# A change to a kernel

A Trainium2 kernel in raw Bass. Each change is traced through the code before it is run; then its result is given, and at the end why.

## The inputs

From the reference program:

~~~python
D_MODEL = 1024
BATCH = 1
SEQ = 256
DEPTH = 1
N_HEADS = 8
N_KV_HEADS = 2
HEAD_DIM = 64
WINDOW = 128
BLOCK = 128
ATTN_Q = N_HEADS * HEAD_DIM
ATTN_KV = N_KV_HEADS * HEAD_DIM
N_BUCKETS = 32
MAX_EXACT = N_BUCKETS // 2
MAX_DISTANCE = 128
GM_WIDTH = 512
GM_GROUPS = 4
GM_GROUP_DIM = GM_WIDTH // GM_GROUPS
GM_CHUNK = 128
IN_WIDTH = ATTN_Q + 2 * ATTN_KV + 2 * GM_WIDTH + 2 * D_MODEL
N_GROUPS = 4
EXPERTS_PER_GROUP = 8
N_EXPERTS = N_GROUPS * EXPERTS_PER_GROUP
TOP_K = 2
D_EXPERT = 512
MOE_BLOCK = 128
EPS = 1e-6
NEG = -1e30
DEPTH_2 = 2
CHUNK = 64
CONV_CH = 512
CONV_WIDTH = 3
GLA_HEADS = 4
GLA_DK = 64
GLA_DV = 128
GLA_KW = GLA_HEADS * GLA_DK
GLA_VW = GLA_HEADS * GLA_DV
GATE_RANK = 16
GATE_NORMALIZER = 16.0
GATE_LOG_MIN = -1.0
MIX_WIDTH = CONV_CH + GLA_VW
IN_WIDTH_2 = 3 * CONV_CH + 2 * GLA_KW + 2 * GLA_VW + GATE_RANK
D_FF = 2816
N_EXPERTS_2 = 8
D_FF_EXPERT = 2816
N_DENSE = (DEPTH_2 + 1) // 2
N_MOE = DEPTH_2 // 2
LN_EPS = 1e-5
RMS_EPS = 1e-6
def setup_inputs(seed=0):
    out = dict(first_inputs(seed))
    for name, value in second_inputs(seed + 1).items():
        if name != "x":
            out[name + "_2"] = value
    return out
def setup_inputs(seed=0):
    import zlib
    import numpy as np
    out = dict(_drawn_inputs(seed))
    spreads = {}
    factors = {'sinks': 4.456,
     'gm_ln_g': 3.038,
     'gm_ln_b': 2.764,
     'b_router_g': 8.0,
     'b_router_e': 3.885,
     'gk_b_2': 7.548,
     'gla_norm_w_2': 5.591}
    for name, (base, spread) in spreads.items():
        noise = np.random.default_rng([zlib.crc32(name.encode()), seed]).standard_normal(out[name].shape)
        drawn = base * np.exp(spread * noise) if base else spread * noise
        out[name] = jnp.asarray(drawn.astype(out[name].dtype))
    for name, factor in factors.items():
        out[name] = (out[name] * factor).astype(out[name].dtype)
    return out
~~~

## The kernel

This version passes the check below. Parts that the changes do not touch are left out, as marked.

~~~python
from contextlib import ExitStack
import math
import numpy as np
import concourse.bass as bass
from concourse import mybir
F32 = mybir.dt.float32
I32 = mybir.dt.int32
ALU = mybir.AluOpType
ACT = mybir.ActivationFunctionType
AX = mybir.AxisListType.X
P = 128
D = 1024
KD = D // P
T = 256
TT = T // P
SLOTS = 4
# ... lines 17 to 22 stand in the diff
BUCKETS, MAX_EXACT, MAX_DISTANCE = 32, 16, 128
NEG = -1e30
RMS_EPS = 1e-6
# ... lines 26 to 37 left out
GH, DK, DV, CK = 4, 64, 128, 64
GK_DIV, GK_MIN = 16.0, -1.0
ALPHA = 4.0 ** 0.25
SH1, SC1, G1, SH2, SC2, G2 = range(6)
# ... lines 42 to 52 left out
class Ring:
# ... lines 54 to 60 left out
    def loop(self, n, body):
        base, loads = self.seq, list(self.loads)
        per = 3 * 16 * (body // SLOTS)
        self.seq += n * body
        self.loads = [v + per * n for v in self.loads]
        def at(r, j):
            s = j % SLOTS
            return s, r * per + (loads[s] + 48 * (j // SLOTS + 1)), r * body + (base + j - SLOTS + 1)
        return at
def build(nc, a, out):
    with ExitStack() as ctx:
        def sb(name, shape, dt=F32):
            return ctx.enter_context(nc.sbuf_tensor(name, shape, dt))
        def sem(name):
            return ctx.enter_context(nc.semaphore(name))
        ring = sb("ring", [P, SLOTS, SLOT])
# ... lines 77 to 83 stand in the diff
        ident = sb("ident", [P, P])
        triu = sb("triu", [P, P])
        chunk_triu = sb("chunk_triu", [P, P])
        chunk_tril = sb("chunk_tril", [P, P])
        colA = sb("colA", [P, 104])
        colB = sb("colB", [P, 96])
        csT = sb("csT", [P, 2, KD])
        modT = sb("modT", [P, 3, 48])
# ... lines 92 to 98 left out
        relD = sb("relD", [P, BUCKETS * HEADS])
        starts = sb("starts", [P, BUCKETS + 1])
        sinkB = sb("sinkB", [P, HEADS])
        stat = sb("stat", [P, 128])
# ... lines 103 to 108 left out
        chosen_by = sb("chosen_by", [P, TT, NE1])
        fits = sb("fits", [P, 2], I32)
# ... lines 111 to 116 stand in the diff
        def view(start, *shape):
            n = int(np.prod(shape))
            v = arena[:, start:start + n]
            if len(shape) == 2:
                v = v.rearrange("p (a b) -> p a b", a=shape[0])
            if len(shape) == 3:
                v = v.rearrange("p (a b c) -> p a b c", a=shape[0], b=shape[1])
            return v
        bias = view(0, HEADS, 384)
        pT = view(0, 6, CH)
        prob = view(3072, 6, CH)
# ... lines 128 to 131 left out
        gv = view(7680, TT, 512)
        guT = view(8704, 4, T)
# ... lines 134 to 143 stand in the diff
        wsT = view(5120, 4, P)
        bsB = view(5632, 4, P)
# ... lines 146 to 177 left out
        ps = ctx.enter_context(nc.psum_tensor("ps", [P, 8, CH], F32))
# ... lines 179 to 184 left out
        ada_full, ada_step, row_copied, mod_full = (
            sem(s) for s in ("ada_full", "ada_step", "row_copied", "mod_full"))
        got_x, got_vec, got_pos, got_spatial, got_router, got_rows = (
            sem(s) for s in ("got_x", "got_vec", "got_pos", "got_spatial", "got_router", "got_rows"))
        got_layer, got_gains = sem("got_layer"), sem("got_gains")
        stored = sem("stored")
        consts_step, first_consts, bias_started, consts_ready = (
            sem(s) for s in ("consts_step", "first_consts", "bias_started", "consts_ready"))
        dist_ready, bias_pool, pool_step = sem("dist_ready"), sem("bias_pool"), sem("pool_step")
# ... lines 194 to 199 left out
        H = {s: c.sem for s, c in S.items()}
        silu_c, exps_done, sink_exp, gk_e, gk_l, router_exp = (
            sem(s) for s in ("silu_c", "exps_done", "sink_exp", "gk_e", "gk_l", "router_exp"))
# ... lines 203 to 205 left out
        def slot(s, kt, cols):
            return ring[:, s, 0:kt * cols].rearrange("p (k n) -> p k n", k=kt)
# ... lines 208 to 221 left out
        def _(sp):
            r = Ring()
            def load(parts):
# ... lines 225 to 227 left out
                at = 0
# ... lines 229 to 251 left out
            def load_experts(gate, up, down, ne, body_e, units, ada=None):
                body = body_e * units
                at = r.loop(ne // body_e, body)
# ... lines 255 to 279 left out
            sp.dma_start(slot(s, KD, 768)[:, :, 512:640], chunk_k(w, SK, SV)).then_inc(ring_full[s], 16)
            sp.dma_start(slot(s, KD, 768)[:, :, 640:768], chunk_k(w, SV, SGU)).then_inc(ring_full[s], 16)
# ... lines 282 to 303 left out
        def _(pool):
            n = [0]
            def const(ins, wait=True):
                n[0] += 1
                ins.then_inc(consts_step, 1)
                if wait:
                    pool.wait_ge(consts_step, n[0])
            const(pool.memset(ident[:, :], 0.0))
            const(pool.affine_select(out=ident[:, :], in_=ident[:, :], compare_op=ALU.not_equal, fill=1.0, base=0,
                                     pattern=[[-1, P]], channel_multiplier=1), wait=False)
            const(pool.memset(ones[:, :], 1.0), wait=False)
# ... lines 315 to 334 stand in the diff
            pool.dma_start(rowB[:, 0, 512:1024], a["gm_ln_b"][0].partition_broadcast(P)).then_inc(got_rows, 16)
            const(pool.memset(chunk_triu[:, :], 1.0))
            const(pool.affine_select(out=chunk_triu[:, :], in_=chunk_triu[:, :], compare_op=ALU.is_ge, fill=0.0,
                                     base=0, pattern=[[1, P]], channel_multiplier=-1))
            const(pool.memset(chunk_triu[0:CK, CK:P], 0.0))
            const(pool.memset(chunk_tril[:, :], 1.0))
            const(pool.affine_select(out=chunk_tril[:, :], in_=chunk_tril[:, :], compare_op=ALU.is_ge, fill=0.0,
# ... lines 342 to 350 stand in the diff
            pool.memset(stat[:, 127:128], 1.0).then_inc(consts_ready, 1)
            pool.wait_ge(dist_ready, 1)
# ... lines 353 to 368 stand in the diff
            used = 2
            for layer in range(2):
                for one, two in ((a["ln1_g_2"][layer], a["ln1_b_2"][layer]),
                                 (a["ln2_g_2"][layer], a["ln2_b_2"][layer])):
                    pool.wait_ge(H["rows_used"], used)
                    for i, v in enumerate((one, two)):
                        pool.dma_start(rowB[:, i, :], v.partition_broadcast(P)).then_inc(got_rows, 16)
                    used += 1
        @block.scalar
        def _(act):
# ... lines 379 to 391 left out
            ws = prob[:, 0, :].rearrange("p (g s) -> p g s", g=4)
            load(ws, a["gm_w_s"][0].rearrange("g t s -> t g s"), got_spatial)
# ... lines 394 to 399 stand in the diff
            load(w_router[:, :, 4:36], a["w_router_e"][0].rearrange("(k p) n -> p k n", p=P), got_router)
            load(w_router2[:, :, :], a["router_w_2"][0].rearrange("(k p) n -> p k n", p=P), got_router)
# ... lines 402 to 408 left out
            na = [0]
            def group():
# ... lines 411 to 419 stand in the diff
                    for j in range(4):
                        ins = act.activation(hT[:, 4 + j, t * P:(t + 1) * P], ps[:, bank, j * P:(j + 1) * P],
                                             ACT.Identity, scale=scale_col[:, 4 + j:5 + j], bias=shift[:, 4 + j:5 + j])
                    ins.then_inc(a_free, 1)
            def sec(s, m=0):
                return modT[:, m, s * KD:(s + 1) * KD]
# ... lines 426 to 432 stand in the diff
                bank = group()
                act.activation(guT[:, 2 * g:2 * g + 2, :], ps[:, bank, :].rearrange("p (a b) -> p a b", a=2),
# ... lines 435 to 446 left out
            for g in range(6):
# ... lines 448 to 450 left out
                for i in range(nh):
                    w = CH // nh
                    ins = act.activation(prob[:, g, i * w:(i + 1) * w], prob[:, g, i * w:(i + 1) * w], ACT.Exp,
                                         bias=stat[:, 16 + st + i:17 + st + i], accum_out=stat[:, 32 + st + i:33 + st + i])
# ... lines 455 to 490 left out
            for layer in range(2):
                transposed(shift_col)
                for t in range(TT):
                    bank = group()
                    act.activation(sg_tok[:, t, :], ps[:, bank, :], ACT.Silu).then_inc(a_free, 1)
# ... lines 496 to 526 left out
        def _(dve):
            nv, nf = [0], [0]
            def step(ins, name="dve_step", wait=True):
                c = S[name]
                c.n += 1
                ins.then_inc(c.sem, 1)
                if wait:
                    dve.wait_ge(c.sem, c.n)
                return ins
            def group():
                nf[0] += 1
                dve.wait_ge(v_full, nf[0])
                nv[0] += 1
                return (nv[0] - 1) % 4
            def freed(ins):
                ins.then_inc(v_free, 1)
            def freed_wait(ins):
                ins.then_inc(v_free, 1)
                dve.wait_ge(v_free, nv[0])
            def bank2(b):
# ... lines 547 to 552 stand in the diff
            step(dve.tensor_scalar(hi_r, posrow, 16, None, ALU.arith_shift_right))
            step(dve.tensor_scalar(lo_r, posrow, 65535, None, ALU.bitwise_and))
            ci = stat[:, 0:4].bitcast(I32)
            step(dve.tensor_scalar(ci[:, 0:2], poscol[:, :], 16, None, ALU.arith_shift_right))
            step(dve.tensor_scalar(ci[:, 2:4], poscol[:, :], 65535, None, ALU.bitwise_and))
            step(dve.tensor_copy(stat[:, 4:8], ci))
            step(dve.tensor_copy(posf[:, 2, :], hi_r))
            step(dve.tensor_copy(posf[:, 3, :], lo_r))
# ... lines 561 to 585 stand in the diff
            EARLY = 5
# ... lines 587 to 594 stand in the diff
                        bk = r_ * 4 + (4 * lo + i)
                        m, other = ((mask_v, mask_w), (mask_w, mask_v))[i % 2]
                        dve.wait_ge(H["dve_step"], r_ * 8 + (base + 2 * i))
# ... lines 598 to 605 stand in the diff
            rows_got = 0
            def rstd(dst, src, mul, eps):
# ... lines 608 to 617 left out
            def rms(dst):
                for t in range(TT):
                    step(dve.tensor_tensor_reduce(out=tok[:, t, :], in0=x[:, t, :], in1=x[:, t, :], scale=1.0,
                                                  scalar=0.0, op0=ALU.mult, op1=ALU.add, accum_out=stat[:, 80 + t:81 + t]))
                rstd(stat[:, 82:84], stat[:, 80:82], 1.0 / D, RMS_EPS)
                for t in range(TT):
                    ins = dve.tensor_scalar(dst[:, t, :], x[:, t, :], stat[:, 82 + t:83 + t], None, ALU.mult)
                return ins
            def transposed(scale, shift):
                for t in range(TT):
# ... lines 628 to 631 left out
                    freed(ins)
                dve.wait_ge(v_free, nv[0])
# ... lines 634 to 644 stand in the diff
            freed_wait(dve.tensor_copy(colC[:, :, :], ps[:, b, 0:5 * KD].rearrange("p (a b) -> p a b", a=5)))
# ... lines 646 to 652 stand in the diff
            b = group()
            freed(dve.tensor_copy(kT, ps[:, b, 0:T]))
            b = group()
            freed(dve.tensor_copy(v_tok, ps[:, b, 0:T].rearrange("p (a b) -> p a b", a=2)))
            dve.wait_ge(v_free, nv[0])
            step(dve.memset(stat[:, 123:124], 0.0), "qkv_ready", wait=False)
# ... lines 659 to 670 left out
                step(dve.tensor_tensor(scale_col[:, :], scale_col[:, :], gain, ALU.mult), "tokens_normed")
                transposed(scale_col, shift_col)
            def layer_norm(w, v, eps):
                m = w // 512
                for t in range(TT):
                    for i in range(m):
                        at = 84 + 12 * t + 6 * i
# ... lines 678 to 685 left out
                for t in range(TT):
                    step(dve.tensor_scalar(v[:, t, :], v[:, t, :], stat[:, 108 + 2 * t:109 + 2 * t],
                                           stat[:, 82 + t:83 + t], ALU.subtract, ALU.mult))
# ... lines 689 to 692 left out
            layer_norm(512, gv, RMS_EPS)
            affine(gv, rowB[:, 0, 0:512], rowB[:, 0, 512:1024])
# ... lines 695 to 700 stand in the diff
                step(dve.tensor_tensor(tok[:, t, 0:512].rearrange("p (a b) -> p a b", a=4), bank4(b), bsB[:, :, :], ALU.add))
                freed(dve.tensor_tensor(guT[:, :, t * P:(t + 1) * P], guT[:, :, t * P:(t + 1) * P],
                                        tok[:, t, 0:512].rearrange("p (a b) -> p a b", a=4), ALU.mult))
            dve.wait_ge(v_free, nv[0])
            step(dve.memset(stat[:, 125:126], 0.0), "yb_ready", wait=False)
            dve.wait_ge(bias_pool, 1)
            for g in range(6):
                nh = 4 if g < 2 else 2
                w = CH // nh
# ... lines 710 to 714 left out
                freed_wait(dve.scalar_tensor_tensor(out=pg, in0=ps[:, b, :].rearrange("p (a b) -> p a b", a=nh),
# ... lines 716 to 720 left out
            for blk in range(2):
                ins = dve.tensor_tensor(stat[:, 48 + 8 * blk:56 + 8 * blk], sinkB[:, :],
# ... lines 723 to 731 left out
            for g in range(6):
# ... lines 733 to 735 left out
                step(dve.tensor_tensor(pg, pg, stat[:, 32 + st:32 + st + nh].unsqueeze(2)
                                       .to_broadcast([P, nh, CH // nh]), ALU.mult), "probs_ready", wait=False)
            for g in range(6):
                b = group()
                freed_wait(dve.tensor_copy(pT[:, g, :], ps[:, b, :]))
                step(dve.memset(stat[:, 126:127], 0.0), "pT_ready", wait=False)
# ... lines 742 to 745 left out
            step(dve.memset(stat[:, 120:121], 0.0), "ya_ready", wait=False)
            for g in range(4):
                b = group()
                freed_wait(dve.tensor_tensor(gaT[:, 2 * g:2 * g + 2, :], gaT[:, 2 * g:2 * g + 2, :], bank2(b), ALU.mult))
                ins = dve.tensor_tensor(gaT[:, 2 * g:2 * g + 2, :], gaT[:, 2 * g:2 * g + 2, :],
                                        gbT[:, 2 * g:2 * g + 2, :], ALU.add)
                step(ins, "merged_ready")
            def gated_sum(g, keep, cuts, a_groups=None):
                for i, (c0, c1) in enumerate(cuts):
                    for t in range(TT):
# ... lines 756 to 766 left out
                        freed_wait(dve.tensor_tensor(tok[:, t, c0:c1], ps[:, b, 0:c1 - c0], gB[:, g, c0:c1], ALU.mult))
# ... lines 768 to 770 left out
            step(rms(tok), "tokens_normed", wait=False)
# ... lines 772 to 785 left out
            freed_wait(dve.tensor_tensor(logits, ps[:, b, 0:72].rearrange("p (a b) -> p a b", a=2),
# ... lines 787 to 829 left out
            def slots(layer, ne, cap, extra):
                step(dve.tensor_scalar(chosen_by[:, :, 0:ne], combine[:, :, 0:ne], 0.0, None, ALU.is_gt),
                     "chosen_ready")
                step(dve.memset(tok[:, :, :], 0.0), wait=False)
                step(dve.memset(y_slot, 0.0), wait=False)
                step(dve.memset(pickT, 0.0), wait=False)
                b = group()
                step(dve.memset(slot_of[:, :, ne:ne + extra], -1.0), wait=False)
# ... lines 838 to 842 left out
                freed_wait(dve.tensor_reduce(stat[:, 112:113], ps[:, b, 2 * ne:3 * ne], AX, ALU.max))
# ... lines 844 to 849 left out
            def ada_sums(i):
                dve.wait_ge(ada_full, i * 16 + 16)
                for k in range(KD):
                    if k == 0:
                        ins = dve.tensor_scalar(ada_part, ada_w[:, 0, :], csT[:, 1, 0:1], None, ALU.mult)
                    else:
                        ins = dve.scalar_tensor_tensor(out=ada_part, in0=ada_w[:, k, :], scalar=csT[:, 1, k:k + 1],
# ... lines 857 to 863 left out
            def unit(q, u, j, e, last, weight, seq, first):
# ... lines 865 to 870 left out
                if last:
                    dve.wait_ge(ring_free, seq + 1)
                    for t in range(TT):
                        for half in range(2):
# ... lines 875 to 877 left out
                            else:
                                ins = dve.scalar_tensor_tensor(out=dst, in0=ps[:, 2 * t + half, :], scalar=weight(t),
# ... lines 880 to 893 left out
            def experts_slots(q, n, body_e, units, seq, cap, epg, with_ada):
# ... lines 895 to 917 left out
                def combined(i, k):
                    for c in range(4):
                        t, half = c // 2, c % 2
# ... lines 921 to 965 left out
            def gated_ffn(keep):
                for t in range(TT):
                    step(dve.tensor_tensor(tok[:, t, :], tok[:, t, :], gB[:, 1, :], ALU.mult))
                    step(dve.scalar_tensor_tensor(out=x[:, t, :], in0=x[:, t, :], scalar=keep, in1=tok[:, t, :],
                                                  op0=ALU.mult, op1=ALU.add))
            gated_ffn(1.0)
            rms(x)
            step(dve.memset(stat[:, 126:127], 0.0))
            dve.wait_ge(v_free, nv[0])
            for layer in range(2):
                if layer == 0:
# ... lines 977 to 982 stand in the diff
                dve.wait_ge(a_free, A_DECAYS[layer] - 4)
                affine(x, rowB[:, 0, :], None if layer == 0 else rowB[:, 1, :])
                step(dve.memset(stat[:, 121:122], 0.0), "rows_used")
                for g in range(2):
                    b = group()
                    freed(dve.tensor_copy(cbT[:, 2 * g:2 * g + 2, :], bank2(b)))
                for g in range(2):
                    b = group()
                    freed_wait(dve.tensor_copy(ccT[:, 2 * g:2 * g + 2, :], bank2(b)))
                step(dve.memset(zT[:, :, 0:2], 0.0))
                for g in range(2):
                    b = group()
                    freed_wait(dve.tensor_tensor(zT[:, 2 * g:2 * g + 2, 2:T + 2], ccT[:, 2 * g:2 * g + 2, :], bank2(b), ALU.mult))
                for dst in (q2T, k2T, k_tok):
                    b = group()
                    freed_wait(dve.tensor_copy(dst, bank2(b)))
                for t in range(TT):
                    b = group()
                    freed_wait(dve.tensor_copy(v2[:, t, :], ps[:, b, :]))
                b = group()
                freed_wait(dve.tensor_copy(glT, ps[0:16, b, 0:T]))
                step(dve.memset(stat[:, 124:125], 0.0), "glow_ready", wait=False)
                b = group()
                dve.wait_ge(got_layer, 48 * (layer + 1))
                freed_wait(dve.tensor_tensor(gk, bank2(b), gkbB[:, :].unsqueeze(1).to_broadcast([P, 2, T]), ALU.add))
# ... lines 1008 to 1014 left out
                for tap in range(3):
                    for c in range(4):
# ... lines 1017 to 1020 left out
                        else:
                            ins = dve.scalar_tensor_tensor(out=conv[:, c, :], in0=src, scalar=w, in1=conv[:, c, :],
# ... lines 1023 to 1026 left out
                step(dve.scalar_tensor_tensor(out=q2T, in0=q2T, scalar=DK ** -0.5, in1=ebT, op0=ALU.mult, op1=ALU.mult),
                     wait=False)
                step(dve.tensor_tensor(k2T, k2T, enbT, ALU.mult), wait=False)
                step(dve.tensor_tensor(k_tok, k_tok, er, ALU.mult), "gla_in")
                for par in range(2):
                    b = group()
                    freed_wait(dve.tensor_tensor(scT[:, par, :, :], bank4(b),
                                                 chunk_triu[:, :].unsqueeze(1).to_broadcast([P, 4, P]), ALU.mult))
                step(dve.memset(stat[:, 125:126], 0.0), "gla_scores", wait=False)
                sg8 = sg_tok.rearrange("p t (a v) -> p (t a) v", v=DV)
                step(dve.tensor_tensor(sg8, sg8,
                                       glnB[:, :].unsqueeze(1).to_broadcast([P, TT * GH, DV]), ALU.mult), wait=False)
                for c in range(3):
                    b = group()
                    if c == 0:
                        freed_wait(dve.tensor_copy(state[:, 0, :, :], ps[:, b, 0:2 * DV].rearrange("p (a b) -> p a b", a=2)))
                    else:
                        for f in range(2):
                            ins = dve.scalar_tensor_tensor(out=state[:, c, f, :], in0=state[:, c - 1, f, :],
                                                           scalar=ebT[:, f, c * CK + CK - 1:c * CK + CK],
                                                           in1=ps[:, b, f * DV:(f + 1) * DV], op0=ALU.mult, op1=ALU.add)
                        freed_wait(ins)
                step(dve.memset(stat[:, 126:127], 0.0), "states_ready", wait=False)
                for par in range(2):
                    b = group()
                    freed_wait(dve.tensor_copy(
# ... lines 1053 to 1060 left out
                for t in range(TT):
                    step(dve.tensor_tensor(o8[:, GH * t:GH * t + GH, :], o8[:, GH * t:GH * t + GH, :],
                                           stat[:, 8 + GH * t:8 + GH * t + GH].unsqueeze(2).to_broadcast([P, GH, DV]),
                                           ALU.mult), "o_normed", wait=False)
                step(dve.memset(stat[:, 121:122], 0.0), "layer_used")
                for t in range(TT):
                    b = group()
                    freed_wait(dve.tensor_copy(ygT[:, :, t * P:(t + 1) * P], bank4(b)))
                step(dve.memset(stat[:, 120:121], 0.0), "ya_ready", wait=False)
# ... lines 1070 to 1081 left out
                    step(dve.tensor_scalar(scale_col[:, :], sec(SC2, 2), 1.0, None, ALU.add), "tokens_normed")
# ... lines 1083 to 1090 left out
                else:
                    b = group()
                    freed_wait(dve.tensor_copy(r2(0, 8), ps[:, b, 0:16].rearrange("p (a b) -> p a b", a=2)))
                    m1, m2 = rt[:, 310:312], rt[:, 312:314]
                    top2(r2(0, 8), r2(160, 8), r2(176, 8), r2(192, 8), m1, m2, sc2)
                    step(dve.tensor_tensor(rt[:, 16:18], m2, m1, ALU.subtract), wait=False)
# ... lines 1097 to 1114 left out
        def _(pe):
# ... lines 1116 to 1118 left out
            def mm(*args, **kw):
                ins = pe.matmul(*args, **kw)
                if owed[0]:
                    ins.then_inc(ring_free, 1)
                    owed[0] = False
                    return None
                return ins
# ... lines 1126 to 1149 left out
            def transposes(src, n, rows_, bank, rid=P):
                for j in range(n):
                    last = tr(ps[0:P, bank, j * rows_:(j + 1) * rows_], src(j), ident[0:rid, 0:rid])
                return last
            pe.wait_ge(first_consts, 1)
            pe.wait_ge(got_vec, 112)
            pe.transpose(ps[:, gv_(), 0:104], vecA, ident[0:104, 0:104]).then_inc(v_full, 1)
            pe.transpose(ps[:, gv_(), 0:96], vecB, ident[0:96, 0:96]).then_inc(v_full, 1)
            pe.wait_ge(got_spatial, 32)
            for t in range(2):
                transposes(lambda j: prob[:, 0, (2 * t + j) * P:(2 * t + j + 1) * P], 2, P, gv_()).then_inc(v_full, 1)
# ... lines 1161 to 1178 stand in the diff
                    columns(3).then_inc(mod_full, 1)
# ... lines 1180 to 1192 stand in the diff
                    for half, (bank, full) in enumerate(((gv_(), v_full), (ga_(), a_full))):
                        transposes(lambda j: src[:, t, (4 * half + j) * P:(4 * half + j + 1) * P], 4, P, bank)\
# ... lines 1195 to 1198 left out
            def feature_major(w, rhs, tiles, bank, cols=lambda f: f * P, kt=KD, m=P):
                for i, f in enumerate(tiles):
                    for k in range(kt):
                        last = mm(ps[0:m, bank, i * T:(i + 1) * T], w[:, k, cols(f):cols(f) + m], rhs(k),
# ... lines 1203 to 1215 left out
            pe.wait_ge(got_gains, 80)
            pe.transpose(ps[:, gv_(), 0:5 * KD], vecC, ident[0:5 * KD, 0:5 * KD]).then_inc(v_full, 1)
# ... lines 1218 to 1224 stand in the diff
                feature_major(w, h_rhs, (2 * g, 2 * g + 1), gv_()).then_inc(v_full, 1)
            feature_major(w, h_rhs, (4,), gv_()).then_inc(v_full, 1)
            bank = gv_()
            token_major(h_lhs, w, 0, 640, 768, bank)
            token_major(h_lhs, w, 1, 640, 768, bank, at=P).then_inc(v_full, 1)
            free()
            pe.wait_ge(H["mod_read"], 1)
            s = take()
            for g in range(2):
                feature_major(slot(s, KD, CH), h_rhs, (2 * g, 2 * g + 1), ga_()).then_inc(a_full, 1)
            free()
            s = take()
            for t in range(TT):
                token_major(h_lhs, slot(s, KD, CH), t, 0, CH, ga_()).then_inc(a_full, 1)
            free()
            for c in range(4):
                s = take()
# ... lines 1242 to 1247 stand in the diff
                for g in range(4):
                    last = mm(ps[:, bank, g * P:(g + 1) * P], gv[:, t, g * P:(g + 1) * P], wsT[:, g, :],
# ... lines 1250 to 1252 left out
            for g in range(6):
# ... lines 1254 to 1256 left out
                for i in range(nh):
                    hd = h0 + i
                    base, j = HD * (hd // GROUP_HEADS), hd % GROUP_HEADS
# ... lines 1260 to 1265 left out
            for g in range(4):
                feature_major(slot(s, 4, D), lambda k: guT[:, k, :], (2 * g, 2 * g + 1), gv_(), kt=4).then_inc(v_full, 1)
# ... lines 1268 to 1271 left out
            for blk in range(2):
                pe.wait_ge(H["pT_ready"], 2 + 4 * blk)
                bank = gv_()
                for hd in range(HEADS):
                    base, kv = HD * (hd % 2), hd // GROUP_HEADS
# ... lines 1277 to 1280 left out
                    else:
                        for kt in range(2):
                            at = (2 * (hd % 2) + kt) * P
# ... lines 1284 to 1300 left out
            pe.wait_ge(H["tokens_normed"], 2)
# ... lines 1302 to 1349 left out
            def experts_slots(q, at, n, body_e, units, cap, epg, with_ada):
# ... lines 1351 to 1365 left out
                def combine_(i, k, done, first=False):
                    pe.wait_ge(q["y_free"], done)
                    for c in range(4):
                        t, half = c // 2, c % 2
# ... lines 1370 to 1423 left out
            def experts(layer, q, n, body_e, units, cap, epg, with_ada):
                at = r.loop(n, body_e * units)
# ... lines 1426 to 1450 left out
            for layer in range(2):
                pe.wait_ge(H["tokens_normed"], 3 + 2 * layer)
# ... lines 1453 to 1455 left out
                for c in range(3):
                    s = take()
                    for g in range(2):
                        feature_major(slot(s, KD, CH), h_rhs, (2 * g, 2 * g + 1), gv_()).then_inc(v_full, 1)
# ... lines 1460 to 1497 left out
                for par in range(2):
                    base, bank = DK * par, gv_()
                    for t in range(TT):
                        for f in range(2):
                            at = (2 * t + f) * P
# ... lines 1503 to 1515 left out
                for par in range(2):
                    base, bank = DK * par, gv_()
                    for t in range(TT):
                        for f in range(2):
                            at = (2 * t + f) * P
                            hd = 2 * f + par
# ... lines 1522 to 1562 left out
                if layer == 0:
# ... lines 1564 to 1566 left out
                    prev = None
                    for j in range(U2):
# ... lines 1569 to 1572 left out
                        prev = s
# ... lines 1574 to 1600 left out
~~~

## The check

Each version is built for the chip and then run in the instruction-level simulator with its race detector on. The run must end, and the outputs must be finite and agree with the reference within bounds. A version can fail by a data race, a semaphore race, a deadlock, NaN or inf, wrong values, a read of memory that it has not written, or a refusal by the build. The simulator fills memory that was never written with NaN and refuses most reads of bytes that still belong to an earlier tile.

## Change 1, to the kernel above

~~~diff
--- before.py
+++ after.py
@@ -17,6 +17,7 @@
 FU = 256
 SLOT = 3 * FU * KD
 CH = 512
+ROW2 = 32
 HEADS, HD, GROUP_HEADS = 8, 64, 4
 POOL_HEADS = (6, 7)
 ATTN_SCALE = HD ** -0.5
@@ -77,7 +78,6 @@
         x = sb("x", [P, TT, D])
         hT = sb("hT", [P, KD, T])
         tok = sb("tok", [P, TT, D])
-        colsB = sb("colsB", [P, KD, P])
         gB = sb("gB", [P, 2, D])
         rowB = sb("rowB", [P, 2, D])
         arena = sb("arena", [P, 13824])
@@ -111,6 +111,7 @@
         iota = sb("iota", [P, SL])
         ones = sb("ones", [P, P])
         strict = sb("strict", [P, P])
+        band_mask = sb("band_mask", [P, 2, P])
         gkw2 = sb("gkw2", [16, T])
         gkbB = sb("gkbB", [P, T])
         glnB = sb("glnB", [P, DV])
@@ -134,10 +135,12 @@
         gaT = view(9728, KD, T)
         gbT = view(11776, KD, T)
         dist = view(3584, 384)
-        mask_v = view(3968, 384)
-        mask_w = rowB[:, 1, 0:384]
-        pool_add = (view(4352, 384), view(4736, 384))
-        ada_row = view(7680, 2, CH)
+        dist_lo = view(3968, 384)
+        near = dist[:, 0:2 * P]
+        mask_v = view(3968, 2 * P)
+        mask_w = rowB[:, 1, 0:2 * P]
+        pool_add = (view(4352, 2 * P), view(4736, 2 * P))
+        ada_row = view(7680, 2, CH // 2)
         posf = view(10880, 4, T)
         posrow = view(11904, T).bitcast(I32)
         relB = view(12160, BUCKETS * HEADS)
@@ -315,20 +318,21 @@
             const(pool.memset(triu[:, :], 1.0))
             const(pool.affine_select(out=triu[:, :], in_=triu[:, :], compare_op=ALU.is_ge, fill=0.0, base=0,
                                      pattern=[[1, P]], channel_multiplier=-1))
+            const(pool.memset(strict[:, :], 1.0))
+            const(pool.affine_select(out=strict[:, :], in_=strict[:, :], compare_op=ALU.is_ge, fill=0.0, base=-1,
+                                     pattern=[[1, P]], channel_multiplier=-1))
             pool.memset(stat[:, 117:118], 1.0).then_inc(first_consts, 1)
             const(pool.iota(starts[:, 0:MAX_EXACT], [[1, MAX_EXACT]], base=0, channel_multiplier=0,
                             allow_small_or_imprecise_dtypes=True))
             const(pool.memset(starts[:, 0:1], -3e38), wait=False)
             for b, s in enumerate(bucket_starts()[MAX_EXACT - 1:] + [3e38]):
                 const(pool.memset(starts[:, b + MAX_EXACT:b + MAX_EXACT + 1], s), wait=False)
-            const(pool.memset(bias[:, :, :], 0.0))
-            for h in range(HEADS):
-                for part in range(3):
-                    lo = part * P
-                    sign, base = (-1, 0) if part != 1 else (1, -1)
-                    const(pool.affine_select(out=bias[:, h, lo:lo + P], in_=bias[:, h, lo:lo + P],
-                                             compare_op=ALU.is_ge, fill=NEG, base=base,
-                                             pattern=[[sign, P]], channel_multiplier=-sign), wait=False)
+            const(pool.memset(bias[:, :, :], 0.0), wait=False)
+            const(pool.memset(band_mask[:, :, :], 0.0))
+            for part, (sign, base) in enumerate(((-1, 0), (1, -1))):
+                const(pool.affine_select(out=band_mask[:, part, :], in_=band_mask[:, part, :],
+                                         compare_op=ALU.is_ge, fill=NEG, base=base,
+                                         pattern=[[sign, P]], channel_multiplier=-sign), wait=False)
             pool.wait_ge(consts_step, n[0])
             pool.memset(stat[:, 118:119], 1.0).then_inc(bias_started, 1)
             pool.dma_start(rowB[:, 0, 0:512], a["gm_ln_g"][0].partition_broadcast(P)).then_inc(got_rows, 16)
@@ -342,9 +346,6 @@
                                      base=-1, pattern=[[-1, P]], channel_multiplier=1))
             const(pool.memset(chunk_tril[CK:P, 0:CK], 0.0))
             const(pool.iota(iota[:, :], [[1, SL]], base=0, channel_multiplier=0, allow_small_or_imprecise_dtypes=True))
-            const(pool.memset(strict[:, :], 1.0))
-            const(pool.affine_select(out=strict[:, :], in_=strict[:, :], compare_op=ALU.is_ge, fill=0.0, base=-1,
-                                     pattern=[[1, P]], channel_multiplier=-1))
             for i in range(8):
                 const(pool.memset(rev[:, i:i + 1], float(8 - i)), wait=False)
             pool.wait_ge(consts_step, n[0])
@@ -353,16 +354,25 @@
             k = 0
             for b in range(BUCKETS):
                 for i, h in enumerate(POOL_HEADS):
-                    ins = pool.tensor_scalar(pool_add[i], dist, starts[:, b:b + 1],
+                    ins = pool.tensor_scalar(pool_add[i], near, starts[:, b:b + 1],
                                              relD[:, b * HEADS + h:b * HEADS + h + 1], ALU.is_ge, ALU.mult)
                 ins.then_inc(pool_step, 1)
                 k += 1
                 pool.wait_ge(pool_step, k)
                 for i, h in enumerate(POOL_HEADS):
-                    ins = pool.tensor_tensor(bias[:, h, :], bias[:, h, :], pool_add[i], ALU.add)
+                    ins = pool.tensor_tensor(bias[:, h, 0:2 * P], bias[:, h, 0:2 * P], pool_add[i], ALU.add)
                 ins.then_inc(pool_step, 1)
                 k += 1
                 pool.wait_ge(pool_step, k)
+            for h in POOL_HEADS:
+                ins = pool.tensor_tensor(bias[:, h, 2 * P:3 * P], bias[:, h, P:2 * P], band_mask[:, 0, :], ALU.add)
+            ins.then_inc(pool_step, 1)
+            pool.wait_ge(pool_step, k + 1)
+            for h in POOL_HEADS:
+                ins = pool.tensor_tensor(bias[:, h, 0:2 * P].rearrange("p (a b) -> p a b", a=2),
+                                         bias[:, h, 0:2 * P].rearrange("p (a b) -> p a b", a=2), band_mask[:, :, :], ALU.add)
+            ins.then_inc(pool_step, 1)
+            pool.wait_ge(pool_step, k + 2)
             pool.memset(stat[:, 119:120], 0.0).then_inc(bias_pool, 1)
             pool.wait_ge(H["rows_used"], 1)
             pool.dma_start(rowB[:, 0, :], a["final_g"].partition_broadcast(P)).then_inc(got_rows, 16)
@@ -394,6 +404,9 @@
             load(bsB[:, :, :], a["gm_b_s"][0].rearrange("g t -> (g t)").partition_broadcast(P)
                  .rearrange("p (g t) -> p g t", g=4), got_spatial)
             load(x[:, :, :], a["x"][0].rearrange("(t p) d -> p t d", p=P), got_x)
+            act.wait_ge(H["cols_ready"], 1)
+            act.activation(csT[:, 0, :], colA[:, 48:56], ACT.Silu)
+            act.activation(csT[:, 1, :], colA[:, 72:80], ACT.Silu).then_inc(silu_c, 1)
             for i, v in enumerate((a["final_g"], a["ln1_g_2"][0], a["ln1_b_2"][0], a["ln2_g_2"][0], a["ln2_b_2"][0])):
                 load(vecC[i * KD:(i + 1) * KD, :], v.rearrange("(r p) -> r p", p=P), got_gains)
             load(w_router[:, :, 0:4], a["w_router_g"][0].rearrange("(k p) n -> p k n", p=P), got_router)
@@ -411,9 +424,6 @@
                 act.wait_ge(a_full, na[0] + 1)
                 na[0] += 1
                 return 4 + (na[0] - 1) % 4
-            act.wait_ge(H["cols_ready"], 1)
-            act.activation(csT[:, 0, :], colA[:, 48:56], ACT.Silu)
-            act.activation(csT[:, 1, :], colA[:, 72:80], ACT.Silu).then_inc(silu_c, 1)
             def transposed(shift):
                 for t in range(TT):
                     bank = group()
@@ -426,7 +436,9 @@
             with act.Fori(0, 3) as h:
                 for c in range(4):
                     act.wait_ge(ring_free, h * 4 + (c + 1))
-                    act.activation(ada_row[0:1, c % 2, :], ps[0:1, 4 + c % 2, :], ACT.Copy).then_inc(row_copied, 1)
+                    act.activation(ada_row[0:1, c % 2, :], ps[0:1, 4 + c % 2, 0:CH // 2], ACT.Copy)
+                    act.activation(ada_row[ROW2:ROW2 + 1, c % 2, :], ps[ROW2:ROW2 + 1, 4 + c % 2, 0:CH // 2], ACT.Copy)\
+                       .then_inc(row_copied, 1)
             act.wait_ge(H["scale_ready"], 1)
             transposed(sec(SH1))
             for g in range(2):
@@ -547,6 +559,11 @@
                 return ps[:, b, :].rearrange("p (a b) -> p a b", a=2)
             def bank4(b):
                 return ps[:, b, :].rearrange("p (a b) -> p a b", a=4)
+            b = group()
+            freed(dve.tensor_copy(colA[:, :], ps[:, b, 0:104]))
+            b = group()
+            freed_wait(dve.tensor_copy(colB[:, :], ps[:, b, 0:96]))
+            step(dve.tensor_copy(stat[:, 120:121], colA[:, 0:1]), "cols_ready")
             dve.wait_ge(got_pos, 64)
             posi = posf[:, 0:2, :].bitcast(I32)
             hi_r, lo_r = posi[:, 0, :], posi[:, 1, :]
@@ -561,25 +578,23 @@
             for t, (lo, w) in enumerate(((0, P), (P, T))):
                 step(dve.tensor_scalar(dist[:, lo:lo + w], posf[:, 2, 0:w], stat[:, 4 + t:5 + t], -65536.0,
                                        ALU.subtract, ALU.mult))
-                step(dve.tensor_scalar(mask_v[:, lo:lo + w], posf[:, 3, 0:w], stat[:, 6 + t:7 + t], -1.0,
+                step(dve.tensor_scalar(dist_lo[:, lo:lo + w], posf[:, 3, 0:w], stat[:, 6 + t:7 + t], -1.0,
                                        ALU.subtract, ALU.mult))
             step(dve.tensor_copy(relD[:, 0:HEADS], relB[:, 0:HEADS]), wait=False)
             step(dve.tensor_tensor(relD[:, HEADS:], relB[:, HEADS:], relB[:, 0:(BUCKETS - 1) * HEADS], ALU.subtract))
-            dve.tensor_tensor(dist, dist, mask_v, ALU.add).then_inc(dist_ready, 1)
+            step(dve.tensor_tensor(dist, dist, dist_lo, ALU.add))
+            dve.wait_ge(first_consts, 1)
+            prev, cur = dist[:, P:2 * P], dist[:, 2 * P:3 * P]
+            step(dve.tensor_tensor(prev, prev, strict[:, :], ALU.mult), wait=False)
+            step(dve.scalar_tensor_tensor(out=cur, in0=strict[:, :], scalar=1.0, in1=cur, op0=ALU.subtract, op1=ALU.mult))
+            dve.tensor_tensor(prev, prev, cur, ALU.subtract).then_inc(dist_ready, 1)
             dve.wait_ge(dist_ready, 1)
-            b = group()
-            freed(dve.tensor_copy(colA[:, :], ps[:, b, 0:104]))
-            b = group()
-            freed_wait(dve.tensor_copy(colB[:, :], ps[:, b, 0:96]))
-            step(dve.tensor_copy(stat[:, 120:121], colA[:, 0:1]), "cols_ready")
             for t in range(2):
                 b = group()
                 freed_wait(dve.tensor_tensor(wsT[:, 2 * t:2 * t + 2, :], ps[:, b, 0:256].rearrange("p (a b) -> p a b", a=2),
                                              triu[:, :].unsqueeze(1).to_broadcast([P, 2, P]), ALU.mult))
             def gates(m, one):
-                for g, s in enumerate((G1, G2)):
-                    step(dve.tensor_copy(colsB[:, :, :], sec(s, m).unsqueeze(2).to_broadcast([P, KD, P])),
-                         "gate_cols", wait=False)
+                for g in range(2):
                     for half in range(2):
                         b = group()
                         freed_wait(dve.tensor_scalar(gB[:, g, half * CH:(half + 1) * CH], ps[:, b, :], one, None, ALU.add))
@@ -587,8 +602,8 @@
             def relative_bias(lo, hi):
                 base = S["dve_step"].n
                 def mask(bk, m):
-                    dve.tensor_scalar(m, dist, starts[:, bass.ds(bk, 1)], None, ALU.is_ge).then_inc(H["dve_step"], 1)
-                dve.tensor_scalar(mask_v, dist, starts[:, 4 * lo:4 * lo + 1], None, ALU.is_ge).then_inc(H["dve_step"], 1)
+                    dve.tensor_scalar(m, near, starts[:, bass.ds(bk, 1)], None, ALU.is_ge).then_inc(H["dve_step"], 1)
+                dve.tensor_scalar(mask_v, near, starts[:, 4 * lo:4 * lo + 1], None, ALU.is_ge).then_inc(H["dve_step"], 1)
                 base += 1
                 with dve.Fori(0, hi - lo) as r_:
                     for i in range(4):
@@ -598,8 +613,8 @@
                         mask(bk + 1, other)
                         for hd in range(6):
                             ins = dve.scalar_tensor_tensor(
-                                out=bias[:, hd, :], in0=m, scalar=relD[:, bass.ds(bk * HEADS + hd, 1)],
-                                in1=bias[:, hd, :], op0=ALU.mult, op1=ALU.add)
+                                out=bias[:, hd, 0:2 * P], in0=m, scalar=relD[:, bass.ds(bk * HEADS + hd, 1)],
+                                in1=bias[:, hd, 0:2 * P], op0=ALU.mult, op1=ALU.add)
                         ins.then_inc(H["dve_step"], 1)
                 S["dve_step"].n = base + 8 * (hi - lo)
                 dve.wait_ge(H["dve_step"], S["dve_step"].n)
@@ -634,11 +649,11 @@
                 step(dve.memset(stat[:, 122:123], 0.0), "hT_ready", wait=False)
             def sec(s, m=0):
                 return modT[:, m, s * KD:(s + 1) * KD]
+            dve.wait_ge(got_x, 16)
+            step(rms(tok), "tokens_normed", wait=False)
             dve.wait_ge(bias_started, 1)
             dve.wait_ge(consts_ready, 1)
             relative_bias(0, EARLY)
-            dve.wait_ge(got_x, 16)
-            step(rms(tok), "tokens_normed", wait=False)
             dve.wait_ge(mod_full, 3)
             step(dve.tensor_tensor(modT[:, 0, :], ps[:, 7, 0:48], colA[:, 0:48], ALU.add), "mod_read")
             b = group()
@@ -646,7 +661,6 @@
             step(dve.scalar_tensor_tensor(out=scale_col[:, :], in0=sec(SC1), scalar=1.0, in1=colA[:, 56:64],
                                           op0=ALU.add, op1=ALU.mult), "scale_ready")
             transposed(scale_col, sec(SH1))
-            gates(0, 0.0)
             for g in range(2):
                 b = group()
                 freed(dve.tensor_copy(qT[:, 2 * g:2 * g + 2, :], bank2(b)))
@@ -695,6 +709,12 @@
             step(dve.memset(stat[:, 124:125], 0.0), "vn_ready")
             step(dve.memset(stat[:, 121:122], 0.0), "rows_used")
             relative_bias(EARLY + 1, 8)
+            step(dve.tensor_tensor(bias[:, 0:6, 2 * P:3 * P], bias[:, 0:6, P:2 * P],
+                                   band_mask[:, 0:1, :].to_broadcast([P, 6, P]), ALU.add))
+            step(dve.tensor_tensor(bias[:, 0:6, 0:2 * P], bias[:, 0:6, 0:2 * P],
+                                   band_mask[:, :, :].rearrange("p a b -> p (a b)").unsqueeze(1).to_broadcast([P, 6, 2 * P]),
+                                   ALU.add))
+            gates(0, 0.0)
             dve.wait_ge(got_spatial, 32)
             for t in range(TT):
                 b = group()
@@ -977,6 +997,7 @@
                     modulate(colC[:, 0, :], None, SC1, SH1, 1)
                 else:
                     modulate(colC[:, 3, :], colC[:, 4, :], SC1, SH1, 2)
+                step(dve.memset(stat[:, 123:124], 0.0), "gate_cols", wait=False)
                 gates(layer + 1, 1.0)
                 rows_got += 16 if layer == 0 else 32
                 dve.wait_ge(got_rows, rows_got)
@@ -1161,18 +1182,21 @@
             def ada():
                 pe.wait_ge(silu_c, 1)
                 assert r.seq == 0
-                with pe.Fori(0, 3) as h:
-                    def columns(c):
+                for h in range(3):
+                    def columns(c, h=h):
                         pe.wait_ge(row_copied, h * 4 + (c + 1))
                         for f in range(4):
-                            last = mm(ps[:, 7, bass.ds(h * 16 + (4 * c + f), 1)],
-                                      ada_row[0:1, c % 2, f * P:(f + 1) * P], ones[0:1, 0:1], start=True, stop=True)
+                            row, at = ROW2 * (f // 2), (f % 2) * P
+                            last = mm(ps[:, 7, h * 16 + 4 * c + f:h * 16 + 4 * c + f + 1],
+                                      ada_row[row:row + 1, c % 2, at:at + P], ones[row:row + 1, 0:1], start=True, stop=True)
                         return last
                     for c in range(4):
                         pe.wait_ge(ring_full[c], h * 16 + 16)
                         for k in range(KD):
-                            last = mm(ps[0:1, 4 + c % 2, :], csT[:, 0, k:k + 1], slot(c, KD, CH)[:, k, :],
-                                      start=(k == 0), stop=(k == KD - 1))
+                            for g in range(2):
+                                last = mm(ps[g * ROW2:g * ROW2 + 1, 4 + c % 2, 0:CH // 2], csT[:, 0, k:k + 1],
+                                          slot(c, KD, CH)[:, k, g * CH // 2:(g + 1) * CH // 2],
+                                          start=(k == 0), stop=(k == KD - 1))
                         last.then_inc(ring_free, 1)
                         if c:
                             columns(c - 1)
@@ -1180,13 +1204,15 @@
                 for _ in range(12):
                     r.take(1)
             def gates(m):
-                for g in range(2):
-                    pe.wait_ge(H["gate_cols"], 2 * m + g + 1)
+                if m:
+                    pe.wait_ge(H["gate_cols"], m)
+                for s in (G1, G2):
                     for half in range(2):
                         bank = gv_()
                         for j in range(4):
-                            last = mm(ps[:, bank, j * P:(j + 1) * P], colsB[:, 4 * half + j, :], ident[:, :],
-                                      start=True, stop=True)
+                            col = s * KD + 4 * half + j
+                            last = mm(ps[:, bank, j * P:(j + 1) * P], modT[:, m, col:col + 1].to_broadcast([P, P]),
+                                      ident[:, :], start=True, stop=True)
                         last.then_inc(v_full, 1)
             def token_transposes(src):
                 for t in range(TT):
@@ -1218,7 +1244,6 @@
             pe.wait_ge(H["tokens_normed"], 1)
             token_transposes(tok)
             hT_ready(1)
-            gates(0)
             s = take(10)
             w = slot(s, KD, 768)
             for g in range(2):
@@ -1242,6 +1267,7 @@
                 for g in range(2):
                     feature_major(slot(s, KD, CH), h_rhs, (2 * g, 2 * g + 1), ga_()).then_inc(a_full, 1)
                 free()
+            gates(0)
             pe.wait_ge(H["vn_ready"], 1)
             for t in range(TT):
                 bank = gv_()
~~~

### Trace

1. Hunks in order.
- `ROW2 = 32` is added.
- `colsB` is removed and `band_mask` [P,2,P] is added.
- Views: `dist_lo` 3968..4352, `near` = dist[0:256], `mask_v` 3968..4224, narrower `mask_w` and `pool_add`, `ada_row` [2,256] at 7680.
- Pool: `strict` is built before `first_consts`, `bias` is only zeroed, `band_mask` is filled.
- Pool bias loop works on columns 0:256, followed by two band adds on `pool_step`.
- ACT: the Silu pair moves up among the loads, and there are two row copies (partitions 0 and 32) per `row_copied`.
- DVE: the colA/colB copies move first, `dist` is folded with `strict`, `gates` loses its copies, `rms` moves before `relative_bias`, band adds are added for heads 0..5, `gates(0)` moves later, and there is one `gate_cols` memset per layer.
- PE: `ada` is unrolled, with two column halves on PSUM partitions 0 and 32 of banks 4/5. `columns` reads rows 0 and 32 into bank 7. `gates` reads `modT` broadcast, and `gates(0)` moves later.

2. Is the folded bias correct? `strict` keeps 1 where j - p - 1 >= 0, so j > p. `prev` becomes prev·strict and `cur` becomes (strict-1)·cur. Then prev - cur = prev·strict + cur·(1-strict): the previous block for j > p, the current block for j <= p. `band_mask[0]` (sign -1, base 0) keeps p - j >= 0, and `band_mask[1]` keeps j - p - 1 >= 0. Part 2 = merged + mask0 is taken before parts 0/1 get their masks, ordered by `step` on DVE and by `pool.wait_ge(pool_step, k + 1)` on Pool. With k = 64 after the loop, the increments reach 65 and 66 and match the waits. The masks equal the old parts 0, 1, 2, so the arithmetic holds.

3. Are the fold's accesses ordered? `strict` is written under waited `const` calls before `first_consts`, which DVE now waits on. The `wait=False` op writes `prev` and its neighbour writes `cur`, a disjoint range. The neighbour's wait is for `c.n`, which counts both. `mask_v` overwrites `dist_lo` only after the waited `dist + dist_lo` step. `dist_ready` fires on the last fold op, so Pool reads a finished `near`.

4. `band_mask` and `bias` zeroing: the `bias` memset no longer waits, but the next `const` waits for n[0], which includes it. `pool.wait_ge(consts_step, n[0])` precedes `bias_started`, and DVE waits on `bias_started` before any band add. Both buffers are written before their first read.

5. Deadlock from the moved blocks? DVE's first `group()` needs the PE transposes, which need `first_consts` and `got_vec` 112. ACT now waits on `cols_ready` among its loads. The definition of the `got_vec` loads lies in lines left out (379 to 391, 402 to 408). The printed loads after the wait feed `got_gains` and `got_router`, neither needed for `cols_ready`. The order of DVE groups is colA, colB, wsT×2, which matches the PE order.

6. `gates(0)` position. PE runs it after the four gate slots and before `pe.wait_ge(H["vn_ready"], 1)`. DVE consumes it after `vn_ready` and the band adds, and before the two spatial groups. Neither printed stretch shows a V-group in between, so four groups pair with four. They take four fresh banks after `v_tok`, whose free has happened. PE then passes `vn_ready`, which DVE raised earlier. `modT[:,0]` is covered by `pe.wait_ge(H["mod_read"], 1)`. For m = 1 and 2, `gate_cols` counts 1 and 2, matching `wait_ge(gate_cols, m)`. It follows `modulate`. The removed waits were `gate_cols` 1..6, and they guarded only `colsB`.

7. New `gates` operand: the stationary operand is `modT[:, m, col:col+1].to_broadcast([P, P])`, fp32 in SBUF with free step 0. The result is out[i,n] = modT[n,col], the same value as before. The Trainium skill does not say whether a zero step is legal for a stationary operand, so a build refusal stays possible and cannot be shown.

8. Row matmuls in `ada`, c = 0, h = 0. k = 0 issues g = 0 to partition 0 and g = 1 to partition 32, both in bank 4 columns 0:256 and both with `start`. Does the second start clear the first group's bits? The Trainium skill, PSUM — Partial Sum Buffer, states that groups in different quadrants of one bank are independent, and these are quadrants 0 and 1. Both operands start at partition 0, so these are column tiles, which may share a bank. The slices `g * CH // 2` evaluate as (g·512)//2, giving 0:256 and 256:512. The sums are right.

9. Bank 4/5 reuse. For c = 2, PE writes bank 4 after `columns(0)` waited for `row_copied` 1. That increment sits on the second ACT copy, and the ACT queue is strict FIFO. For h = 1, c = 0, PE has passed `columns(3)` with `row_copied` 4. For h = 2, c = 3, `columns(1)` waited for 10 before bank 5 is rewritten. The ACT overwrite of `ada_row[c%2]` waits on `ring_free` c+1, from a matmul issued after `columns(c-2)`, and matmuls complete in order. These orderings are unchanged by the split.

10. `columns`, c = 0, h = 0: f = 0,1 use row 0 and at 0,128, writing bank 7 columns 0 and 1. f = 2,3 use row 32 and at 0,128, writing columns 2 and 3. The values map correctly, since g = 1 holds original columns 256:512. On the last trip h = 2, c = 3, the columns are 44..47, inside the 48 that DVE reads. Each matmul has K = 1, M = 128, N = 1 and writes all 128 partitions of bank 7.

11. Are those four writes safe together? The Trainium skill, TensorE: Matmul & The Clock Gate, states that the row tile follows the start partition of `lhsT`/`rhs`. So f = 1 is row tile 0 and f = 2 is row tile 32, and such tiles run concurrently. The PSUM page warns that two TensorE writes from different row tiles of one tiling mode into one bank and quadrant collide, with silently wrong sums at 1 to 2 columns, and that software must synchronise them. Between `ada_row[0:1, ...]` at f = 1 and `ada_row[32:33, ...]` at f = 2 the loop has no wait: the only wait is `row_copied` before the loop, and only `last` can increment. All four go to `ps[:, 7, ...]`. The old code used row 0 alone. Some printed loops over partition bases give each `par` its own bank (`base, bank = DK * par, gv_()`). The `blk` loop varies `base` inside one bank, but its matmul lines are left out. This conflict occurs on the first `columns(0)` call and on all twelve.

12. Weighing. The values, counts and first writes close in steps 2 to 10. The zero-step stationary operand of step 7 might be refused, but no printed line shows that. The unsynchronised row-tile writes into bank 7 in step 11 follow from printed lines, occur on every schedule, and come early in the run. The forecast is a PSUM bank conflict reported as a data race, with a pass possible if the detector treats queue order between matmuls as sufficient.

Verdict before the run: it fails with a data race (chance of passing: 38 in 100).

### Result

The version failed with a data race.

~~~text
PsumBankConflict: PSUM bank conflict (core 0): PE WRITE(ps) and the earlier PE WRITE(ps) both use PSUM bank 7, partitions 0-31, and nothing orders them: the earlier instruction is PE instruction #40 and engine PE is only synchronized with PE instructions through #22. PSUM collision: two Tensor Engine matmuls from different row tiles (stationary operands at SBUF partitions 0 and 32, tiling mode 32x128) write the same PSUM bank quadrant (partitions 0-127 and 0-127) without ordering. The PE array runs different row tiles of one tiling mode concurrently; on trn2 this is NRT error 1004 (PSUM_COLLISION) at 4 or more fp32 columns per matmul and silently wrong sums at 1-2 columns.
Prior Instruction I-5208 :  PE Matmult out=[dt.float32@ps_set+3585:[[4096, 128], [1, 1]]] in=[dt.float32@ones_set:[[128, 1], [1, 1]], dt.float32@arena_set+7808:[[13824, 1], [1, 128]]] start_tensor_calc=True stop_tensor_calc=True tile_size=(32, 128) tile_position=(0, 0) 
Current Instruction I-5209 :  PE Matmult out=[dt.float32@ps_set+3586:[[4096, 128], [1, 1]]] in=[dt.float32@ones_set+4096:[[128, 1], [1, 1]], dt.float32@arena_set+450048:[[13824, 1], [1, 128]]] start_tensor_calc=True stop_tensor_calc=True tile_size=(32, 128) tile_position=(32, 0) 
~~~

## Trying a fix

Step 11 found this: the prior matmul is f = 1 on `ones` partition 0, the current one f = 2 on partition 32, both in bank 7. Each row tile needs its own bank; bank 6 is unused until after `mod_read`, and the next `columns` call is covered too.

~~~diff
--- before.py
+++ after.py
@@ -656,5 +656,9 @@
             relative_bias(0, EARLY)
             dve.wait_ge(mod_full, 3)
-            step(dve.tensor_tensor(modT[:, 0, :], ps[:, 7, 0:48], colA[:, 0:48], ALU.add), "mod_read")
+            for i, mod_bank in enumerate((7, 6)):
+                dst, src, add = (v.rearrange("p (a b) -> p a b", b=4)[:, :, 2 * i:2 * i + 2]
+                                 for v in (modT[:, 0, :], ps[:, mod_bank, 0:48], colA[:, 0:48]))
+                ins = dve.tensor_tensor(dst, src, add, ALU.add)
+            step(ins, "mod_read")
             b = group()
             freed_wait(dve.tensor_copy(colC[:, :, :], ps[:, b, 0:5 * KD].rearrange("p (a b) -> p a b", a=5)))
@@ -1188,5 +1192,5 @@
                         for f in range(4):
                             row, at = ROW2 * (f // 2), (f % 2) * P
-                            last = mm(ps[:, 7, h * 16 + 4 * c + f:h * 16 + 4 * c + f + 1],
+                            last = mm(ps[:, 7 - f // 2, h * 16 + 4 * c + f:h * 16 + 4 * c + f + 1],
                                       ada_row[row:row + 1, c % 2, at:at + P], ones[row:row + 1, 0:1], start=True, stop=True)
                         return last
~~~

Row tile 0 now writes only bank 7 and row tile 32 only bank 6. The two adds read just the written columns of each bank, and `mod_read` still rises once, after both. The first ACT groups take banks 4 and 5, and bank 6 likely comes next, after PE waits for `mod_read`. `mod_full` on the last matmul covers the earlier ones, since matmuls complete in order. The main risk left is a hidden fault, such as the zero-step operand in `gates`. Chance of passing: 74 in 100.

The patched version passed the check.

The run confirms that with one bank per row tile the detector is satisfied, and that the two strided adds give `modT` right values; the patched version was not run on a chip. The patch cures the fault and keeps the split rows. It gives up one free PSUM bank and adds one DVE instruction. The cause's "bank 6 is unused until after `mod_read`" rests partly on the left-out `ga_`, a guess that the pass bears out.

## Why change 1 failed

The rule is in the message and in the Trainium skill, PSUM — Partial Sum Buffer: TensorE writes from different row tiles of one tiling mode into one bank and quadrant must be ordered by software. Before the change `columns` read only `ada_row[0:1, ...]`, a single row tile, so queue order sufficed.

A chip would be harmed: the page gives silently wrong sums at 1 to 2 columns, and each output here has 1 column (not run on a chip).

The trace in hindsight. Steps 10 and 11 decided it: the first gives the rows and columns of the four matmuls, the second the conflict.

Step 7's doubt is settled for the build: the zero-step stationary operand was accepted, and the patched version keeps it. Its behaviour on a chip is not shown. The patched version's agreement with the reference also bears out steps 2 and 8 in the simulator. Step 5 rested on the left-out `got_vec` loads, step 6 on the left-out group lines, and step 11's remark on the `blk` loop on left-out matmuls. Step 12 allowed that the detector might accept queue order; it does not across row tiles of one tiling mode.

To carry over. When a change makes matmuls with no wait between them read their operands from different row tiles (start partitions such as 0 and 32), check whether they write the same PSUM bank and quadrant; queue order does not separate different row tiles, so they need different banks or quadrants, or a semaphore wait between them.
